# A change to a kernel

A Trainium2 kernel in Tile. Each change is traced through the code before it is run; then its result is given, and at the end why.

## The reference

~~~python
import numpy as np
def setup_inputs():
    batch = 256
    channels = 256
    length = 4096
    return {
        "x": np.random.randn(batch, channels, length).astype(np.float32),
        "eps": np.float32(1e-5),
    }
def reference(x: np.ndarray, eps: np.float32) -> np.ndarray:
    mean = np.mean(x, axis=2, keepdims=True)
    var = np.var(x, axis=2, keepdims=True)
    return ((x - mean) / np.sqrt(var + eps)).astype(np.float32)
import numpy as _np_drawn
_drawn = setup_inputs
def setup_inputs():
    _np_drawn.random.seed(60284312)
    return _drawn()
~~~

## The kernel

This version passes the check below.

~~~python
from contextlib import ExitStack
import concourse.bass as bass
import concourse.tile as tile
from concourse import bass_utils, mybir
from concourse._compat import with_exitstack
@with_exitstack
def kernel_body(
    ctx: ExitStack,
    tc: tile.TileContext,
    x: bass.AP,
    eps: bass.AP,
    out: bass.AP,
):
    nc = tc.nc
    fp32 = mybir.dt.float32
    AX = mybir.AxisListType
    AF = mybir.ActivationFunctionType
    ALU = mybir.AluOpType
    P = 128
    K = 4
    BUFS = 3
    Q = 3072
    x_flat = x.flatten_outer_dims()
    out_flat = out.flatten_outer_dims()
    n, d = x_flat.shape
    assert n % (P * K) == 0 and d & (d - 1) == 0
    ntiles = n // (P * K)
    x_t = x_flat.rearrange("(t p k) d -> t p k d", p=P, k=K)
    out_t = out_flat.rearrange("(t p k) d -> t p k d", p=P, k=K)
    assert ntiles == 128
    half = K // 2
    pool = ctx.enter_context(tc.tile_pool(name="pool", bufs=1))
    psum = ctx.enter_context(tc.tile_pool(name="psum", bufs=1, space=bass.MemoryType.PSUM))
    eps_tile = pool.tile([P, 1], fp32)
    junk = psum.tile([P, d], fp32)
    X = [pool.tile([P, K, d], fp32, name=f"x{s}") for s in range(BUFS)]
    mean, ss, std, rstd, nbias = (
        [pool.tile([P, K], fp32, name=f"{name}{s}") for s in range(BUFS)]
        for name in ("mean", "ss", "std", "rstd", "nbias")
    )
    loaded = [nc.alloc_semaphore(f"loaded{s}") for s in range(BUFS + 1)]
    stored = [nc.alloc_semaphore(f"stored{s}") for s in range(BUFS + 1)]
    own_v = nc.alloc_semaphore("own_v")
    own_a = nc.alloc_semaphore("own_a")
    means = nc.alloc_semaphore("means")
    stds = nc.alloc_semaphore("stds")
    scaled = nc.alloc_semaphore("scaled")
    done = [nc.alloc_semaphore(f"done{s}") for s in range(BUFS + 1)]
    ready = nc.alloc_semaphore("ready")
    def take(engine, sem, count):
        engine.wait_ge(sem, count)
        engine.sem_clear(sem)
    V, A, S = nc.vector, nc.scalar, nc.sync
    def vector_tile(s, r0=0, k=K, ld=None, dn=None):
        x = X[s]
        ld = loaded[s] if ld is None else ld
        dn = done[s] if dn is None else dn
        own = 0
        def mine(instruction):
            nonlocal own
            own += 1
            return instruction.then_inc(own_v, 1)
        if ld:
            take(V, ld, 16)
        for r in range(r0, r0 + k):
            V.tensor_scalar(
                out=x[:, r, :], in0=x[:, r, :], scalar1=1.0 / d, scalar2=None, op0=ALU.mult, op1=ALU.add,
                accum_out=mean[s][:, r : r + 1],
            ).then_inc(means, 1)
        for b in range(r0, r0 + k, 2):
            c = slice(b, b + 2)
            final = b == r0 + k - 2
            if final:
                take(V, stds, (b - r0) // 2 + 1)
            else:
                V.wait_ge(stds, (b - r0) // 2 + 1)
            mine(V.reciprocal(out=rstd[s][:, c], in_=std[s][:, c]))
            V.wait_ge(own_v, own)
            mine(V.scalar_tensor_tensor(
                out=nbias[s][:, c], in0=mean[s][:, c], scalar=-1.0 / d, in1=rstd[s][:, c], op0=ALU.mult, op1=ALU.mult
            ))
            if final:
                take(V, own_v, own)
            else:
                V.wait_ge(own_v, own)
            if final:
                V.sem_inc(scaled, 1)
            for r in range(b, b + 2):
                c = slice(r, r + 1)
                f = slice(Q, d) if r == r0 + k - 1 else slice(0, d)
                V.tensor_scalar(
                    out=x[:, r, f], in0=x[:, r, f], scalar1=rstd[s][:, c], scalar2=nbias[s][:, c],
                    op0=ALU.mult, op1=ALU.add,
                ).then_inc(dn, 1)
    def scalar_tile(s, r0=0, k=K, ld=None, dn=None):
        x = X[s]
        dn = done[s] if dn is None else dn
        last = r0 + k - 1
        own = 0
        def mine(instruction):
            nonlocal own
            own += 1
            return instruction.then_inc(own_a, 1)
        for r in range(r0, last + 1):
            c = slice(r, r + 1)
            if own:
                A.wait_ge(own_a, own)
            if r == last:
                take(A, means, k)
            else:
                A.wait_ge(means, r - r0 + 1)
            mine(A.activation(
                out=junk, in_=x[:, r, :], func=AF.Square, bias=mean[s][:, c], scale=-float(d), accum_out=ss[s][:, c]
            ))
            if (r - r0) % 2:
                c = slice(r - 1, r + 1)
                if r == last:
                    take(A, own_a, own)
                else:
                    A.wait_ge(own_a, own)
                A.activation(
                    out=std[s][:, c], in_=ss[s][:, c], func=AF.Sqrt, bias=eps_tile, scale=1.0 / d**3
                ).then_inc(stds, 1)
        c = slice(last, last + 1)
        take(A, scaled, 1)
        A.activation(
            out=x[:, last, :Q], in_=x[:, last, :Q], func=AF.Identity, bias=nbias[s][:, c], scale=rstd[s][:, c]
        ).then_inc(dn, 1)
    def rows_of(ap, t):
        if isinstance(t, int):
            return ap[t]
        first, period, count, i = t
        ap = ap[first : first + period * (count - 1) + 1 : period]
        return ap[bass.ds(i, 1)].rearrange("o p k d -> p (o k) d")
    def store(s, t):
        take(S, done[s], K + 1)
        S.dma_start(out=rows_of(out_t, t), in_=X[s][:, :, :]).then_inc(stored[s], 16)
    def load(s, t, wait=True):
        if wait:
            take(S, stored[s], 16)
        S.dma_start(out=X[s][:, :, :], in_=rows_of(x_t, t)).then_inc(loaded[s], 16)
    def half_of(h):
        return slice(h * half, (h + 1) * half)
    def second(sems, s, h):
        return sems[BUFS] if h else sems[s]
    def store_half(s, t, h):
        r = half_of(h)
        take(S, second(done, s, h), half + 1)
        S.dma_start(out=out_t[t][:, r, :], in_=X[s][:, r, :]).then_inc(second(stored, s, h), 16)
    def halves(tile_fn, s, first):
        for h in range(2):
            ld = second(loaded, s, h) if first or h == 0 else False
            tile_fn(s, h * half, half, ld, second(done, s, h))
    last = ntiles - 1
    rounds = (ntiles - 5) // BUFS
    L0 = 2
    with tc.tile_critical():
        for h in range(2):
            r = half_of(h)
            S.dma_start(out=X[0][:, r, :], in_=x_t[0][:, r, :]).then_inc(second(loaded, 0, h), 16)
        load(1, 1, wait=False)
        store_half(0, 0, 0)
        store_half(0, 0, 1)
        load(2, 2, wait=False)
        store(1, 1)
        take(S, stored[BUFS], 16)
        load(0, 3)
        with S.Fori(0, rounds) as i:
            for t in range(L0, L0 + BUFS):
                store(t % BUFS, (t, BUFS, rounds, i))
                load((t + 2) % BUFS, (t + 2, BUFS, rounds, i))
        load(last % BUFS, last)
        store((last - 2) % BUFS, last - 2)
        store((last - 1) % BUFS, last - 1)
        store_half(last % BUFS, last, 0)
        store_half(last % BUFS, last, 1)
        for s in ((last - 2) % BUFS, (last - 1) % BUFS, last % BUFS, BUFS):
            take(S, stored[s], 16)
        V.memset(eps_tile, eps / d**2).then_inc(ready, 1)
        halves(vector_tile, 0, True)
        vector_tile(1)
        with V.Fori(0, rounds) as i:
            for j in range(BUFS):
                vector_tile((L0 + j) % BUFS)
        vector_tile((last - 2) % BUFS)
        vector_tile((last - 1) % BUFS)
        halves(vector_tile, last % BUFS, False)
        take(A, ready, 1)
        halves(scalar_tile, 0, True)
        scalar_tile(1)
        with A.Fori(0, rounds) as i:
            for j in range(BUFS):
                scalar_tile((L0 + j) % BUFS)
        scalar_tile((last - 2) % BUFS)
        scalar_tile((last - 1) % BUFS)
        halves(scalar_tile, last % BUFS, False)
_INS = ['x', 'eps']
_OUTS = [((256, 256, 4096), 'float32')]
_NUMBERS = {'eps': 9.999999747378752e-06}
def kernel(**inputs):
    import numpy as _np
    import concourse.bacc as _bacc
    import concourse.tile as _tile
    from concourse import mybir as _mybir
    from concourse.bass_utils import run_bass_kernel_spmd as _run
    nc = _bacc.Bacc("TRN2", target_bir_lowering=False, num_devices=1)
    arrays, args = {}, []
    for name in _INS:
        if name in _NUMBERS:
            args.append(_NUMBERS[name])
            continue
        a = _np.ascontiguousarray(inputs[name])
        if a.dtype.kind in "iu":
            a = a.astype(_np.int64)
        arrays[f"in_{name}_dram"] = a
        args.append(nc.dram_tensor(f"in_{name}_dram", a.shape, _mybir.dt.from_np(a.dtype), kind="ExternalInput").ap())
    for i, (shape, dtype) in enumerate(_OUTS):
        dt = _mybir.dt.from_np(_np.dtype(dtype))
        args.append(nc.dram_tensor(f"out_{i}_dram", shape, dt, kind="ExternalOutput").ap())
    with _tile.TileContext(nc) as tc:
        kernel_body(tc, *args)
    r = _run(nc, [arrays], core_ids=[0])
    got = tuple(r.results[0][f"out_{i}_dram"] for i in range(len(_OUTS)))
    return got[0]
~~~

## The check

Each version is built for the chip and then run in the instruction-level simulator with its race detector on. The run must end, and the outputs must be finite and agree with the reference within bounds. A version can fail by a data race, a semaphore race, a deadlock, NaN or inf, wrong values, a read of memory that it has not written, or a refusal by the build. The simulator fills memory that was never written with NaN and refuses most reads of bytes that still belong to an earlier tile. Tile gives a tile its slot at its first write; tiles of one tag take their slots in the order in which the code first writes them, while other ready work may be reordered; a deadlock over slots is found when the kernel is built.

## Change 1, to the kernel above

~~~diff
--- before.py
+++ after.py
@@ -47,13 +47,14 @@
     scaled = nc.alloc_semaphore("scaled")
     done = [nc.alloc_semaphore(f"done{s}") for s in range(BUFS + 1)]
     ready = nc.alloc_semaphore("ready")
+    go = [nc.alloc_semaphore(f"go{s}") for s in range(BUFS + 1)]
     def take(engine, sem, count):
         engine.wait_ge(sem, count)
         engine.sem_clear(sem)
-    V, A, S = nc.vector, nc.scalar, nc.sync
+    V, A, G = nc.vector, nc.scalar, nc.gpsimd
     def vector_tile(s, r0=0, k=K, ld=None, dn=None):
         x = X[s]
-        ld = loaded[s] if ld is None else ld
+        ld = go[s] if ld is None else ld
         dn = done[s] if dn is None else dn
         own = 0
         def mine(instruction):
@@ -61,7 +62,7 @@
             own += 1
             return instruction.then_inc(own_v, 1)
         if ld:
-            take(V, ld, 16)
+            take(V, ld, 1)
         for r in range(r0, r0 + k):
             V.tensor_scalar(
                 out=x[:, r, :], in0=x[:, r, :], scalar1=1.0 / d, scalar2=None, op0=ALU.mult, op1=ALU.add,
@@ -132,24 +133,32 @@
         first, period, count, i = t
         ap = ap[first : first + period * (count - 1) + 1 : period]
         return ap[bass.ds(i, 1)].rearrange("o p k d -> p (o k) d")
+    def settle(sem):
+        G.wait_ge(sem, 16)
+        G.inc_swdge_sem([sem], [16], mode="sub")
+    def issue(out, in_, sem):
+        G.dma_start(out=out, in_=in_, single_packet=True).then_inc(sem, 16)
     def store(s, t):
-        take(S, done[s], K + 1)
-        S.dma_start(out=rows_of(out_t, t), in_=X[s][:, :, :]).then_inc(stored[s], 16)
+        take(G, done[s], K + 1)
+        issue(rows_of(out_t, t), X[s][:, :, :], stored[s])
+    def landed(s):
+        settle(loaded[s])
+        G.sem_inc(go[s], 1)
     def load(s, t, wait=True):
         if wait:
-            take(S, stored[s], 16)
-        S.dma_start(out=X[s][:, :, :], in_=rows_of(x_t, t)).then_inc(loaded[s], 16)
+            settle(stored[s])
+        issue(X[s][:, :, :], rows_of(x_t, t), loaded[s])
     def half_of(h):
         return slice(h * half, (h + 1) * half)
     def second(sems, s, h):
         return sems[BUFS] if h else sems[s]
     def store_half(s, t, h):
         r = half_of(h)
-        take(S, second(done, s, h), half + 1)
-        S.dma_start(out=out_t[t][:, r, :], in_=X[s][:, r, :]).then_inc(second(stored, s, h), 16)
+        take(G, second(done, s, h), half + 1)
+        issue(out_t[t][:, r, :], X[s][:, r, :], second(stored, s, h))
     def halves(tile_fn, s, first):
         for h in range(2):
-            ld = second(loaded, s, h) if first or h == 0 else False
+            ld = second(go, s, h) if first or h == 0 else False
             tile_fn(s, h * half, half, ld, second(done, s, h))
     last = ntiles - 1
     rounds = (ntiles - 5) // BUFS
@@ -157,25 +166,32 @@
     with tc.tile_critical():
         for h in range(2):
             r = half_of(h)
-            S.dma_start(out=X[0][:, r, :], in_=x_t[0][:, r, :]).then_inc(second(loaded, 0, h), 16)
+            issue(X[0][:, r, :], x_t[0][:, r, :], second(loaded, 0, h))
         load(1, 1, wait=False)
+        landed(0)
+        landed(BUFS)
+        load(2, 2, wait=False)
         store_half(0, 0, 0)
+        landed(1)
         store_half(0, 0, 1)
-        load(2, 2, wait=False)
         store(1, 1)
-        take(S, stored[BUFS], 16)
+        settle(stored[BUFS])
         load(0, 3)
-        with S.Fori(0, rounds) as i:
+        landed(2)
+        with G.Fori(0, rounds) as i:
             for t in range(L0, L0 + BUFS):
                 store(t % BUFS, (t, BUFS, rounds, i))
                 load((t + 2) % BUFS, (t + 2, BUFS, rounds, i))
+                landed((t + 1) % BUFS)
         load(last % BUFS, last)
+        landed((last - 1) % BUFS)
         store((last - 2) % BUFS, last - 2)
+        landed(last % BUFS)
         store((last - 1) % BUFS, last - 1)
         store_half(last % BUFS, last, 0)
         store_half(last % BUFS, last, 1)
         for s in ((last - 2) % BUFS, (last - 1) % BUFS, last % BUFS, BUFS):
-            take(S, stored[s], 16)
+            settle(stored[s])
         V.memset(eps_tile, eps / d**2).then_inc(ready, 1)
         halves(vector_tile, 0, True)
         vector_tile(1)
~~~

### Trace

**Step 1. The hunks.**
- Semaphores: `go[0..3]` is added. `S` (nc.sync) disappears and `G` (nc.gpsimd) appears.
- `vector_tile`: the default gate changes from `loaded[s]` with count 16 to `go[s]` with count 1.
- Helpers: `settle` is a wait for 16 plus `inc_swdge_sem(..., mode="sub")`. `issue` is a gpsimd DMA with `single_packet=True`. `landed` settles `loaded[s]` and adds 1 to `go[s]`. `store`, `load` and `store_half` are rewritten over them, and `halves` picks its gate from `go`.
- Prologue: `load(2, 2)` moves ahead of the half stores; `landed(0)`, `landed(BUFS)`, `landed(1)` and `landed(2)` are inserted.
- Loop: `G.Fori`, with `landed((t + 1) % BUFS)` after each load.
- Epilogue: two `landed` calls are added, and the final takes become settles. No tile, shape, pool or PSUM bank changes.

**Step 2. Names and legality.** Does any use of `S` survive? The old uses sat in `store`, `load`, `store_half`, the first loads, `S.Fori` and the takes; every one is in a changed line. Each DMA is fp32 to fp32 between DRAM and SBUF, without transpose, which the Trainium skill's page "DMA: Bandwidth & Descriptors" allows from the gpsimd queue. PSUM is still touched only by `junk`, on ScalarE. Four more semaphores make 4 each of loaded, stored, done and go, plus six others: 22 against the 256 on the core, of which some are reserved.

**Step 3. Does `single_packet=True` overrun a packet?** A full tile is 128 partitions, each one run of K·d·4 = 65,536 bytes on both sides. Spread over 16 engines that is 8 runs per engine; a half tile has 8 runs of 32,768 bytes. The page named above gives at most 64 descriptors per packet. With 8 or 16 data descriptors plus one for completion there is room. The printed code does not show how a 64 KiB run is cut, so a residue of doubt stays, of build kind.

**Step 4. Prologue on G, by hand.** Loads issue for X[0] half 0 (`loaded[0]`), half 1 (`loaded[3]`), and tile 1 (`loaded[1]`).
- `landed(0)`: `loaded[0]` goes 16→0, `go[0]`=1. `landed(BUFS)`: `loaded[3]` 16→0, `go[3]`=1.
- `load(2, 2, wait=False)` writes X[2], untouched so far, so the earlier place is harmless.
- `store_half(0, 0, 0)` takes `done[0]` at half+1 = 3: two from V's rows and one from A's Identity. V runs because `halves(vector_tile, 0, True)` takes `go[0]`.
- `landed(1)` gives `go[1]`=1. `store_half(0, 0, 1)` takes `done[3]` at 3, and V had `go[3]` already.
- `store(1, 1)` takes `done[1]` at 5: four from V, one from A; `go[1]` was given before this wait.
- `settle(stored[BUFS])`, then `load(0, 3)` settles `stored[0]`. Both halves of X[0] have left before tile 3 overwrites them.
- `landed(2)` gives `go[2]` for tile 2.

No wait here depends on something G issues later.

**Step 5. Could G block on a store whose tile it has not yet released?** rounds = (128-5)//3 = 41.
- i=0, t=2: store slot 2 (tile 2, released above); load slot 1 with tile 4 after `settle(stored[1])`; `landed(0)` releases tile 3.
- t=3: store slot 0 (tile 3); load slot 2 with tile 5; `landed(1)` releases tile 4.
- t=4: store slot 1 (tile 4); load slot 0 with tile 6; `landed(2)` releases tile 5, which the next trip stores first.
- Middle trip i=20: tiles 62, 63, 64 stored; 64, 65, 66 loaded; 63, 64, 65 released. Slots agree, as 62%3=2.
- i=40: stores 122, 123, 124; loads 124, 125, 126; releases 123, 124, 125.

Slice bounds for t+2=6: `ap[6:127:3]` has 41 entries ending at 126. The release always precedes the store by one position, so the loop closes.

**Step 6. Epilogue.** last=127, slot 1. `load(1, 127)` settles `stored[1]` of tile 124. `landed(0)` releases tile 126. `store(2, 125)` uses tile 125, released at i=40. `landed(1)` releases 127, then `store(0, 126)`. The half stores of X[1] take `done[1]` and `done[3]` at 3. V's `halves(vector_tile, last % BUFS, False)` takes `go[1]` for h=0 and skips for h=1; the whole tile came under `loaded[1]`, so the single gate covers both halves. The final settles cover `stored[2]`, `stored[0]`, `stored[1]`, `stored[3]`, each holding one pending 16.

**Step 7. Is V's clear of `go[s]` ordered with G's next increment?** V waits for 1 and clears before its first row work. G increments `go[s]` again only after `take(G, done[s], K + 1)`, the store, `settle(stored[s])`, a load and `settle(loaded[s])`. V's `done` increments follow its clear, so the path is complete. Likewise G clears `done[s]` before it releases that slot again, and A reaches `done` only through `means`, raised by V after `go`.

**Step 8. May a wait be met by an old 16, if the subtraction runs later than the sequencer's wait?** The Pool queue is FIFO, and per the PSUM page ScalarE/VectorE/GpSimdE queues are strict FIFO, but a sequencer wait may run ahead of queued engine work. For `loaded[0]`: after the subtraction G issues the store of slot 0 behind it on the same queue and waits for that store's 16, so its arrival implies the subtraction ran, before the next `loaded[0]` wait. For `stored[0]`: the next load of slot 0 is issued behind the subtraction, and `landed` waits for its data before the slot is stored again. `stored[3]` is settled once early and used again only at the end. At most one DMA is in flight per semaphore. How `inc_swdge_sem` itself is modelled the Trainium skill does not say.

**Step 9. Data order.** V's read of X[s] follows `G.wait_ge(sem, 16)` and then `G.sem_inc(go[s], 1)`. The full 16 means all data landed, and the increment sits behind a sequencer wait, not behind engine work of G's own. A reads X after `means`. A slot's load waits for the full 16 of its store. VectorE's two-port mode can delay descriptor writing by gpsimd, but it frees the pair at the instruction's end, so only time is lost.

**Step 10. Weighing.** No fault was found in counts, slots, gates or tail. The riskiest new access is V's read of a slot whose DMA completion is now relayed by `go[s]`; `settle(loaded[s])` ahead of `G.sem_inc(go[s], 1)` closes it. What is left open is a builder rule on `single_packet` and the detector's view of the subtraction. A pass is forecast, with a semaphore race or a refusal as the next likeliest ends.

Verdict before the run: it passes the check (chance of passing: 77 in 100).

### Result

The version passed the check. It also gave the right result on a Trainium2 chip.

## Why change 1 passed

A near version deadlocked:

~~~text
DeadlockException: Deadlock detected!
simulate(): machine quiescent with 7 timeline(s) still parked — deadlock:
  The program has branches, so an instruction said to be still to come may never run.
  Core 0: DVE is stuck at I-325 (ISA, kernel.py:53): go0 (Sem118) is 0 and must be >= 1. Everything found on this core that adds to it has run; PL I-125 (IncSwdgeSem, kernel.py:138) is the last in program order.
  Core 0: SP is stuck at I-643 (EventSemaphore): Activation_sequencer_49 (Sem125) is 0 and must be >= 1. ACT I-555 (Drain, just after kernel.py:127) would add 1, but comes 30 instructions after I-507, where ACT is stuck.
[cut]
~~~

From that version to this one:

~~~diff
--- before.py
+++ after.py
@@ -185,4 +185,5 @@
                 landed((t + 1) % BUFS)
         load(last % BUFS, last)
+        landed((last - 1) % BUFS)
         store((last - 2) % BUFS, last - 2)
         landed(last % BUFS)
~~~

The easiest place to break is the pairing of releases and takes of `go[s]`. `vector_tile` now begins with `take(V, ld, 1)` on `go[s]`, and only `landed` adds to it, so each such take needs one `landed` on G before the store that waits for the rows it gates.

Slot 0 holds tiles 0, 3, ..., 126, which is 43 tiles. The prologue gives one release, and `landed((t + 1) % BUFS)` gives 41, for tiles 3 to 123. The epilogue's `landed((last - 1) % BUFS)` gives the last, for tile 126, because last is 127 and 126 % 3 is 0.

The near version lacks exactly that line, so it has 42 releases for 43 takes. Its message says that DVE waits for `go0`, which is 0 and must be at least 1, and that everything found that adds to it has run. DVE is therefore at `vector_tile((last - 1) % BUFS)`. G is then likely parked in `store((last - 1) % BUFS, last - 1)`, waiting for `done[0]`; the cut message does not show it. The SP line waits for an ACT drain that lies after ACT's own stuck point, so it is a consequence.

The rule, one increment for every wait that clears it, comes from the code, and the message confirms it.

The trace in hindsight. The forecast was right. Step 6 decided it: "`landed(0)` releases tile 126" is the line the near version lacks, and step 4's `landed(0)` with step 5's 41 trips give the other 42 releases of slot 0.

Step 7 is false in one place: "G increments `go[s]` again only after `take(G, done[s], K + 1)`". For slot 0's first reuse the takes are in `store_half`, at half + 1 = 3 on `done[0]` and on `done[3]`, not 5. The order still holds, since V clears `go[0]` before its rows raise `done[0]`. Step 9's "not behind engine work of G's own" is unsupported: in `landed` the subtraction stands between the wait and the increment, and the near version's message names an IncSwdgeSem from `settle` as the last instruction that adds to `go0`.

Steps 3 and 8 left `single_packet` and `inc_swdge_sem` open. The build and detector accepted both here, and the separate chip run gave the right result. Step 8's ordering of the subtraction still rests on behaviour the printed code does not show.

To carry over. When a DMA's completion is relayed to a compute engine through a second semaphore that the issuing engine raises, count the relays against the takes for each slot, prologue and epilogue included, and check that each relay stands before the store that waits on that tile.
